# A change to a kernel

A Trainium2 kernel in raw Bass. Each change is traced through the code before it is run; then its result is given, and at the end why.

## The inputs

From the reference program:

~~~python
D_MODEL = 1024
BATCH = 1
SEQ = 512
DEPTH = 2
CTX_LEN = 256
GRID_W = 64
ROPE_BASE = 10000.0
Q_BLOCK = 128
EPS = 1e-6
NEG_INF = -1e30
MLA_HEADS = 8
MLA_Q_RANK = 384
MLA_KV_RANK = 256
MLA_NOPE = 64
MLA_ROPE = 32
MLA_V = 64
SWA_HEADS = 8
SWA_KV_HEADS = 2
SWA_HEAD_DIM = 64
WINDOW = 128
DIFF_HEADS = 8
DIFF_HALF = 64
DIFF_V = 128
N_EXPERTS = 64
N_GROUPS = 8
TOPK_GROUPS = 4
TOP_K = 8
EXPERT_FF = 256
SHARED_FF = 256
ROUTED_SCALE = 2.5
MOE_BLOCK = 128
EVEN_SPLITS = [MLA_Q_RANK, MLA_KV_RANK, MLA_ROPE, SWA_HEADS * SWA_HEAD_DIM,
               SWA_KV_HEADS * SWA_HEAD_DIM, SWA_KV_HEADS * SWA_HEAD_DIM]
EVEN_IN = sum(EVEN_SPLITS)
EVEN_OUT = MLA_HEADS * MLA_V + SWA_HEADS * SWA_HEAD_DIM
ODD_IN = DIFF_HEADS * (4 * DIFF_HALF + DIFF_V)
ODD_OUT = DIFF_HEADS * DIFF_V
N_EVEN = (DEPTH + 1) // 2
N_ODD = DEPTH // 2
kernel_name = 'hybrid_mla_swa_diffattn_moe_dit'
_drawn_inputs = setup_inputs
def setup_inputs(seed: int = 0) -> dict:
    key = jax.random.key(seed)
    ks = iter(jax.random.split(key, 32))
    D = D_MODEL
    def nrm(shape, scale=1.0):
        return jax.random.normal(next(ks), shape, jnp.float32) * scale
    def gain(shape):
        return 1.0 + nrm(shape, 0.02)
    return {
        'x': nrm((BATCH, SEQ, D)),
        'c': nrm((BATCH, D)),
        'ctx': nrm((BATCH, CTX_LEN, D)),
        'c_ctx': nrm((D,)),
        'w_ada': nrm((DEPTH, D, 6 * D), 0.5 * D ** -0.5),
        'b_ada': nrm((DEPTH, 6 * D), 0.02),
        'g_mix': gain((DEPTH, D)),
        'g_ffn': gain((DEPTH, D)),
        'wa_in': nrm((N_EVEN, D, EVEN_IN), D ** -0.5),
        'ga_q': gain((N_EVEN, MLA_Q_RANK)),
        'ga_kv': gain((N_EVEN, MLA_KV_RANK)),
        'wa_uq': nrm((N_EVEN, MLA_Q_RANK, MLA_HEADS * (MLA_NOPE + MLA_ROPE)), MLA_Q_RANK ** -0.5),
        'wa_ukv': nrm((N_EVEN, MLA_KV_RANK, MLA_HEADS * (MLA_NOPE + MLA_V)), MLA_KV_RANK ** -0.5),
        'wa_sink': nrm((N_EVEN, SWA_HEADS)),
        'wa_out': nrm((N_EVEN, EVEN_OUT, D), EVEN_OUT ** -0.5),
        'wc_in': nrm((N_ODD, D, ODD_IN), D ** -0.5),
        'lam_q1': nrm((N_ODD, DIFF_HALF), 0.1),
        'lam_k1': nrm((N_ODD, DIFF_HALF), 0.1),
        'lam_q2': nrm((N_ODD, DIFF_HALF), 0.1),
        'lam_k2': nrm((N_ODD, DIFF_HALF), 0.1),
        'gc_sub': gain((N_ODD, DIFF_V)),
        'wc_out': nrm((N_ODD, ODD_OUT, D), ODD_OUT ** -0.5),
        'w_router': nrm((DEPTH, D, N_EXPERTS), D ** -0.5),
        'b_router': nrm((DEPTH, N_EXPERTS), 0.01),
        'we_gate': nrm((DEPTH, N_EXPERTS, D, EXPERT_FF), D ** -0.5),
        'we_up': nrm((DEPTH, N_EXPERTS, D, EXPERT_FF), D ** -0.5),
        'we_down': nrm((DEPTH, N_EXPERTS, EXPERT_FF, D), EXPERT_FF ** -0.5),
        'ws_gate': nrm((DEPTH, D, SHARED_FF), D ** -0.5),
        'ws_up': nrm((DEPTH, D, SHARED_FF), D ** -0.5),
        'ws_down': nrm((DEPTH, SHARED_FF, D), SHARED_FF ** -0.5),
        'g_final': gain((D,)),
    }
def setup_inputs(seed=0):
    import zlib
    import numpy as np
    out = dict(_drawn_inputs(seed))
    spreads = {}
    factors = {'g_mix': 4.177,
     'ga_q': 8.0,
     'ga_kv': 5.122,
     'wa_sink': 8.0,
     'gc_sub': 4.933,
     'g_final': 2.775}
    for name, (base, spread) in spreads.items():
        noise = np.random.default_rng([zlib.crc32(name.encode()), seed]).standard_normal(out[name].shape)
        drawn = base * np.exp(spread * noise) if base else spread * noise
        out[name] = jnp.asarray(drawn.astype(out[name].dtype))
    for name, factor in factors.items():
        out[name] = (out[name] * factor).astype(out[name].dtype)
    return out
~~~

## The kernel

This version passes the check below. Parts that the changes do not touch are left out, as marked.

~~~python
from contextlib import ExitStack
import numpy as np
import concourse.bass as bass
from concourse import mybir
F32 = mybir.dt.float32
BF16 = mybir.dt.bfloat16
I32 = mybir.dt.int32
U32 = mybir.dt.uint32
F32R = mybir.dt.float32r
ALU = mybir.AluOpType
ACT = mybir.ActivationFunctionType
AX = mybir.AxisListType.X
P = 128
D = 1024
KD = D // P
SEQ, CTX = 512, 256
NL, NT = SEQ // P, (SEQ + CTX) // P
# ... lines 18 to 24 left out
DC = 4 * DHALF + DV
LAM_INIT = 0.8 - 0.6 * float(np.exp(-0.3))
EVEN_IN = QR + KVR + ROPE + SH * SD + 2 * SKV * SD
NE, NG, TOPG, TOPK, FF = 64, 8, 4, 8, 256
ROUTED = 2.5
KF = FF // P
FAR = 16384
CB = 32
RING = 5
XSLOT = RING - 1
# ... lines 35 to 40 left out
        self.rank = [p // 2 if p % 2 == 0 else NE - 1 - p // 2 for p in range(NE)]
# ... lines 42 to 66 left out
PLANS = [Plan(NT, [2, 6, 6] + [5] * 9 + [4] * 19 + [3] * 19 + [2] * 14),
         Plan(NL, [2] + [5] * 4 + [4] * 3 + [3] * 20 + [2] * 26 + [1] * 10)]
C_ID, C_U, C_ONE, C_MP, C_MN = 0, P, 2 * P, 3 * P, 4 * P
# ... lines 70 to 93 left out
    for l, plan in enumerate(PLANS):
# ... lines 95 to 111 left out
class Chain:
    def __init__(self, eng, sem):
        self.eng, self.sem, self.count = eng, sem, {}
    def __call__(self, ins, sem=None):
        sem = self.sem if sem is None else sem
# ... lines 117 to 119 left out
def product(nc, acc, terms, sem=None, start=True, stop=True):
# ... lines 121 to 124 left out
        ins = nc.tensor.matmul(acc, xl, wh, start=False, stop=(stop and i == n - 1))
    if sem is not None:
        ins.then_inc(sem, 1)
def build(nc, a, out):
    with ExitStack() as whole:
# ... lines 130 to 148 left out
        ident = cst[:, C_ID:C_ID + P]
# ... lines 150 to 174 left out
        def stage_front(t_, wq0):
            qmT, kmT, vM, qsT, ksT, vS = (t_[n] for n in ("qmT", "kmT", "vM", "qsT", "ksT", "vS"))
            QN, QUADS, RING = 2048, 6, 2
            STEPS = QUADS * KD
            with ExitStack() as ctx:
# ... lines 180 to 205 left out
                ring = [h[:, 2:4].rearrange("p t d -> p (t d)"), h[:, 4:6].rearrange("p t d -> p (t d)")]
# ... lines 207 to 209 left out
                s_rg = [sem(f"B_rg{i}") for i in range(RING)]
# ... lines 211 to 238 left out
                with nc.Block(no_gpsimd_drain=True) as block:
                    @block.sync
                    def _(sp):
# ... lines 242 to 275 left out
                        for i in range(KD, STEPS):
# ... lines 277 to 284 left out
                            if i - KD >= RING:
                                sp.wait_ge(s_stp, i - RING + 1)
                            sp.dma_start(ring[r], w_ada(i)).then_inc(s_rg[r], 16)
# ... lines 288 to 511 left out
                    def _(pe):
                        def turn(kind, t):
# ... lines 514 to 523 left out
                            elif kind == "C":
# ... lines 525 to 529 left out
                                for k in range(2):
                                    ins = nc.tensor.transpose(dst[:, 3 + k], v[:, k], ident)
                            elif kind == "QS":
                                pe.wait_ge(s_chev, call[3, t] + 1)
                                for j in range(SH // 2):
                                    nc.tensor.transpose(dst[:, j], qst[:, j].rearrange("p g d -> p (g d)"), ident)
                                ins = nc.tensor.transpose(dst[:, 4], kst[:], ident)
                            else:
                                pe.wait_ge(s_chev, call["Q1" if kind == "QM" else "K1", t] + 1)
                                x = qm if kind == "QM" else km
                                for i in range(MH):
                                    ins = nc.tensor.transpose(dst[0:MQ, i], x[:, i], ident)
                            ins.then_inc(s_tp, 1)
                        def step(i):
# ... lines 544 to 547 left out
                            else:
# ... lines 549 to 552 left out
                                pe.wait_ge(s_rg[(i - KD) % RING], 16 * ((i - KD) // RING + 1))
                                w = ring[(i - KD) % RING]
# ... lines 555 to 593 left out
                        for c in range(4):
                            ins = nc.tensor.transpose(psM[:, c * P:(c + 1) * P], mrow[:, c * P:(c + 1) * P], ident)
# ... lines 596 to 619 left out
        def stage_attend0(t_, o, fT, ahead):
# ... lines 621 to 641 left out
            with ExitStack() as ctx:
# ... lines 643 to 653 left out
                psS = ps(ctx, "C_psS", [P, 2, 1024])
# ... lines 655 to 666 left out
                with nc.Block(no_gpsimd_drain=True) as block:
# ... lines 668 to 683 left out
                    def _(pe):
                        def scores(i):
# ... lines 686 to 699 left out
                            if c0 < 512:
                                nc.tensor.matmul(psS[:, i % 2, c0:512], q, kT[:, ks[0] * P:ks[0] * P + 512 - c0], start=True, stop=not masks)
                            for n, (c, m) in enumerate(masks):
                                nc.tensor.matmul(psS[:, i % 2, c:c + P], ident_b[:], mask_b[:, m], start=False, stop=n == len(masks) - 1)
                            nc.tensor.matmul(psS[:, i % 2, 512:512 + CTX], q, kT[:, SEQ:], start=True, stop=True).then_inc(s_s, 1)
                        def turn(i):
# ... lines 706 to 710 left out
                            for b in range(n):
                                bank, c = place(n, b)
                                ins = nc.tensor.transpose(psP[:, bank, c], prob[:, i % 3, b * P:(b + 1) * P], ident)
                            ins.then_inc(s_t, 1)
                        def values(Q, part):
# ... lines 716 to 729 left out
                            if part == 3:
                                ins.then_inc(s_pv, 1)
                                pe.wait_ge(s_rs, Q + 1)
                                for x in range(2):
                                    ins = nc.tensor.transpose(psO[:, Q % 2, 1, x], rsum[:, Q % 2, 2 * x:2 * x + 2].rearrange("p s d -> p (s d)"), ident)
# ... lines 735 to 743 left out
                    def _(dve):
# ... lines 745 to 748 left out
                        def maximum(i):
# ... lines 750 to 753 left out
                            ins = V.tensor_reduce(m, psS[:, i % 2, c0:512 + CTX], AX, ALU.max, negate=True)
# ... lines 755 to 798 left out
                    def _(act):
                        for i in range(N + 8):
                            if i < N:
# ... lines 802 to 806 left out
                                nc.scalar.activation(prob[:, i % 3, 0:len(ks) * P], psS[:, i % 2, c0:512 + CTX], ACT.Exp,
                                                     bias=nmax[:, Q, u:u + 1], accum_out=ssum[:, Q, u:u + 1]).then_inc(s_e, 1)
                            if 2 <= i < N + 2:
# ... lines 810 to 816 left out
                                nc.scalar.activation(pT[:, Q % 2, s, f:n, x * P:(x + 1) * P], psP[:, 1, 0:n - f], ACT.Copy).then_inc(s_eva, 1)
# ... lines 818 to 821 left out
                            if i % 4 == 2 and 0 <= (i - 10) // 4 < NQ:
# ... lines 823 to 826 left out
                                nc.scalar.activation(bsum[:], psO[:, Q % 2, 1], ACT.Copy).then_inc(s_bs, 1)
        def shared_slot(o):
            x = o[:].rearrange("p t d -> p (t d)")
            return (x[:, 2 * D:].rearrange("p (m k n) -> p m k n", m=2, k=KD), x[:, 0:2 * D].rearrange("p (k n) -> p k n", k=KF))
        def raw_in(fT, k):
            return fT[:].rearrange("p k n -> p (k n)")[:, k * D:(k + 1) * D]
        def stage_out(l, nt, o, fT, lg, sel, su, w_out_in, gain_in, ahead):
            turned = gain_in is None
            oT = o[:].rearrange("p t d -> p (t d)").rearrange("p (c n) -> p c n", c=KD)
            with ExitStack() as ctx:
# ... lines 837 to 862 left out
                S = lambda n: sem(f"D{l}_{n}_s")
# ... lines 864 to 866 left out
                s_br, s_sig, s_sw, s_sgu = S("br"), S("sig"), [S("sw0"), S("sw1")], S("sgu")
# ... lines 868 to 878 left out
                with nc.Block(no_gpsimd_drain=True) as block:
                    @block.sync
                    def _(sp):
                        if gain_in is not None:
# ... lines 883 to 902 left out
                    def _(act):
                        link = Chain(act, s_act)
                        if gain_in is not None:
                            act.wait_ge(s_gs, 16)
                            link(nc.scalar.mul(gsub[:], gsub[:], 1.0 - LAM_INIT), s_gsm)
                        def evac(kind, t):
                            if kind == "O" and turned:
                                if t >= 2:
                                    act.wait_ge(s_y, t - 1)
                                nc.scalar.activation(oT_hi[:, t % 2], oT[:, :, t * P:(t + 1) * P], ACT.Copy).then_inc(s_oh, 1)
# ... lines 913 to 915 left out
                            if kind == "O":
                                for b in range(2):
                                    sl = slice(4 * b, 4 * b + 4)
                                    ins = nc.scalar.activation(oT_hi[:, t % 2, sl], psT[:, n % 2, sl], ACT.Copy, scale=gsub[:, 0:1])
                            else:
                                ins = nc.scalar.activation(fT[:, :, t * P:(t + 1) * P], psT[:, n % 2], ACT.Copy)
# ... lines 922 to 934 left out
                        for k in range(KD):
                            act.wait_ge(s_w[k], 16)
                            nc.scalar.activation(w_hi[:, k], w_raw[k], ACT.Copy).then_inc(s_wh, 1)
# ... lines 938 to 950 left out
                        act.wait_ge(s_sgu, 1)
                        nc.scalar.activation(su[:, 0, 0], psY[:, 0, 0:FF], ACT.Silu)
                        nc.scalar.activation(su[:, 1, 0], psY[:, 0, FF:2 * FF], ACT.Copy)
# ... lines 954 to 1042 left out
                    def _(pe):
                        def turn(kind, t):
# ... lines 1045 to 1054 left out
                            for k in range(KD):
                                ins = nc.tensor.transpose(psT[:, n % 2, k], v[:, k], ident)
# ... lines 1057 to 1059 left out
                        for t in range(nt + 1):
# ... lines 1061 to 1075 left out
                            if t == nt:
# ... lines 1077 to 1081 left out
                                ins.then_inc(s_sgu, 1)
# ... lines 1083 to 1095 left out
        def load_gate_up(eng, l, slot, e, landed):
            for m, name in enumerate(("we_gate", "we_up")):
                eng.dma_start(slot[0][:, m], a[name][l, bass.ds(e, 1)].rearrange("o (p k) n -> p (o k) n", p=P)).then_inc(landed, 16)
        def load_down(eng, l, slot, e, landed):
            eng.dma_start(slot[1], a["we_down"][l, bass.ds(e, 1)].rearrange("o (p k) n -> p (o k) n", p=P)).then_inc(landed, 16)
        def expert_of(eng, i):
            return eng.value_load(ctl_i[0:1, bass.ds(i, 1)], min_val=0, max_val=NE - 1)
        def stage_moe(l, nt, fT, lg, sel, su, o, raw):
            NB8 = nt * TOPK
            plan = PLANS[l]
# ... lines 1106 to 1119 stand in the diff
                        flat = fT[:].rearrange("p k n -> p (k n)")
                        slots.append((flat[:, 0:2 * KD * FF].rearrange("p (m k n) -> p m k n", m=2, k=KD),
                                      flat[:, 2 * KD * FF:].rearrange("p (k n) -> p k n", k=KF)))
                    elif s == SHARED:
                        slots.append(shared_slot(o))
                    elif s == RING:
                        slots.append((fT[:].rearrange("p k n -> p (k n)").rearrange("p (m k n) -> p m k n", m=2, k=KD),
                                      su.rearrange("p c u f -> p (c u f)").rearrange("p (k n) -> p k n", k=KF)))
                    else:
                        slots.append((T(f"gu{s}", [P, 2, KD, FF])[:], T(f"dn{s}", [P, KF, D])[:]))
                wgu, wd = slots[SHARED]
                wds = [wd] + ([T("wdc", [P, KF, D])[:]] if nv > 1 else [])
# ... lines 1132 to 1134 left out
                tmp = T("tmp", [P, max(XB * D, 2 * TOPK * 2 * TBL)])
                xb = tmp[:, 0:XB * D].rearrange("p (j d) -> p j d", j=XB)
# ... lines 1137 to 1140 left out
                hT = T("hT", [P, 2, KF, P])
                gi = T("gi", [P, 1], I32)
                si = T("si", [P, 1], I32)
                UPS = su.shape[2]
                sg, up = su[:, 0], su[:, 1]
# ... lines 1146 to 1177 left out
                psG = ps(ctx, f"E{l}_psG", [P, 2, 512])
                psH = ps(ctx, f"E{l}_psH", [P, 4, P])
                psY = ps(ctx, f"E{l}_psY", [P, 2, 512])
                psX = ps(ctx, f"E{l}_psX", [P, 2, 4, P])
# ... lines 1182 to 1187 stand in the diff
                s_ctl, s_free, s_tab, s_tmm, s_tbl, s_dve = (S(n) for n in ("ctl", "free", "tab", "tmm", "tbl", "dve"))
                s_lgu, s_ld = [S(f"lgu{s}") for s in range(ring)], [S(f"ld{s}") for s in range(ring)]
                s_xg, s_xd, s_bear = S("xg"), S("xd"), S("bear")
                s_x, s_sc = [S(f"x{j}") for j in range(XB)], [S("sc0"), S("sc1")]
# ... lines 1192 to 1196 left out
                s_raw = S("raw")
                def extras_of(eng):
                    return eng.value_load(ctl_i[0:1, NCTL:NCTL + 1], min_val=1, max_val=plan.extras)
                with nc.Block(no_gpsimd_drain=True) as block:
                    @block.sync
                    def _(sp):
                        sp.dma_start(wd, kview(a["ws_down"][l])).then_inc(s_wd_, 16)
                        for c in range(nv):
# ... lines 1205 to 1242 stand in the diff
                            if p > ring:
                                sp.wait_ge(s_dn, plan.last[p - 1 - ring] + 1)
                                load_down(sp, l, slots[(p - 1) % ring], before, s_ld[(p - 1) % ring])
                            before = e
                        sp.wait_ge(s_dn, plan.last[NE - 1 - ring] + 1)
                        load_down(sp, l, slots[(NE - 1) % ring], before, s_ld[(NE - 1) % ring])
                        if raw is not None:
                            sp.wait_ge(s_dn, plan.last[NE - ring] + 1)
                            x = raw[:].rearrange("p (h k n) -> p h k n", h=2, k=KD)
# ... lines 1252 to 1255 left out
                    def _(pool):
                        G = nc.gpsimd
                        def hidden(t):
                            if t >= 1:
                                pool.wait_ge(s_gc, t)
                            G.tensor_tensor(up[:, t % UPS], up[:, t % UPS], sg[:, t % UPS], ALU.mult).then_inc(s_hm, 1)
# ... lines 1262 to 1267 left out
                        def gather(g):
                            rows_in(g % XB, gat[:, g:g + 1], s_x[g % XB])
# ... lines 1270 to 1272 left out
                        if nv > 1:
                            G.tensor_tensor(wds[1], wd, bc(yb[:, 1], KF), ALU.mult).then_inc(s_fold, 1)
                            pool.wait_ge(s_fold, 1)
                        G.tensor_tensor(wd, wd, bc(yb[:, 0], KF), ALU.mult).then_inc(s_fold, 1)
                        for t in range(1, nt):
                            hidden(t)
                        pool.wait_ge(s_tbl, 1)
# ... lines 1280 to 1313 left out
                    def _(pe):
# ... lines 1315 to 1324 left out
                        def place_caps():
                            pe.wait_ge(s_at, 1)
                            nc.tensor.matmul(psN[:, 2 * NE:5 * NE], ones[0:NE], at[:, 0:3].rearrange("p c e -> p (c e)"), start=True, stop=True)
                            nc.tensor.matmul(psN[0:1, 5 * NE:6 * NE], idr[:], ident[0:NE, 0:NE], start=True, stop=True).then_inc(s_atr, 1)
                        def place_extras():
                            pe.wait_ge(s_id, 1)
                            nc.tensor.matmul(psN[0:1, 6 * NE:6 * NE + P], idc[:], ident, start=True, stop=True).then_inc(s_idr, 1)
                        def table(t):
                            pe.wait_ge(s_tab, t + 1)
                            for k in range(TOPK):
                                ins = nc.tensor.matmul(psS[:, 0:2 * TBL].rearrange("p (c n) -> p c n", c=2), onep[:, t % 2, k], pay[:, t % 2, k],
                                                       start=(t == 0 and k == 0), stop=(t == nt - 1 and k == TOPK - 1))
                            ins.then_inc(s_tmm, 1)
                        def shared_gate_up(t, k0=0, k1=KD):
                            if t >= 3 and k0 == 0:
                                pe.wait_ge(s_gc, t - 2)
                            for k in range(k0, k1):
                                ins = nc.tensor.matmul(psG[:, t % 2].rearrange("p (v f) -> p v f", v=2), fT[:, k, t * P:(t + 1) * P], wgu[:, :, k],
# ... lines 1343 to 1348 stand in the diff
                                pe.wait_ge(s_shT, t)
                            x = up[:, t % UPS].rearrange("q (p k) -> q k p", k=KF)
                            for k in range(KF):
                                ins = nc.tensor.transpose(psH[:, k], x[:, k], ident)
                            ins.then_inc(s_sht, 1)
                            pe.wait_ge(s_shT, t + 1)
                            if t == 0:
                                pe.wait_ge(s_fold, nv)
                                pe.wait_ge(s_free, 1)
                            if t >= 2:
                                pe.wait_ge(s_ha, t - 1)
                            y, w = psYs[t % 2], wds[0 if t < NL else 1]
                            for b in range(2):
                                for k in range(KF):
                                    ins = nc.tensor.matmul(y[:, b], hT[:, t % 2, k], w[:, k, b * 512:(b + 1) * 512], start=(k == 0), stop=(k == KF - 1))
                            ins.then_inc(s_sdn, 1)
                        def turn_rows(j, done):
                            x = xb[:, j].rearrange("q (p k) -> q k p", k=KD)
                            for k in range(KD):
                                ins = nc.tensor.transpose(psX[:, k // 4, k % 4], x[:, k], ident)
                            ins.then_inc(done, 1)
                        def gate_up(parts, done):
                            for k in range(KD):
                                for c, n, s in parts:
                                    ins = nc.tensor.matmul(psG[c:c + n, 0].rearrange("p (v f) -> p v f", v=2), xT[:, k, c:c + n], slots[s][0][:, :, k],
                                                           start=(k == 0), stop=(k == KD - 1))
                            ins.then_inc(done, 1)
                        def turn_hidden(done):
                            x = hh[:].rearrange("q (p k) -> q k p", k=KF)
                            for k in range(KF):
                                ins = nc.tensor.transpose(psH[:, k], x[:, k], ident)
                            ins.then_inc(done, 1)
                        def down(j, parts, done):
                            for n in range(2):
                                for k in range(KF):
                                    for c, w, s in parts:
                                        ins = nc.tensor.matmul(psY[c:c + w, n], hT[:, j, k, c:c + w], slots[s][1][:, k, n * 512:(n + 1) * 512],
                                                               start=(k == 0), stop=(k == KF - 1))
                            ins.then_inc(done, 1)
                        def rows_turned(g):
                            pe.wait_ge(s_x[g % XB], 16 * (g // XB) + 16)
                            turn_rows(g % XB, s_tx)
                        def parts_of(g):
# ... lines 1392 to 1398 stand in the diff
                                    else:
# ... lines 1400 to 1408 stand in the diff
                            if g == 0:
                                pe.wait_ge(e_end, 1)
                            else:
                                pe.wait_ge(s_y, g)
                            down(g % 2, parts_of(g), s_dn)
                        ranks()
                        if nt > NL:
                            shared_gate_up(1, 0, KD // 2)
                            place_ranks()
                            shared_gate_up(1, KD // 2, KD)
                            place_caps()
                            shared_gate_up(2, 0, KD // 2)
                            place_extras()
                            shared_gate_up(2, KD // 2, KD)
                            for t in range(nt):
                                shared_down(t)
                                if t + 3 < nt:
                                    shared_gate_up(t + 3)
                                if t < nt // 2:
                                    table(2 * t)
                                    table(2 * t + 1)
                        else:
# ... lines 1431 to 1449 stand in the diff
                            pe.wait_ge(e_xa, x + 1)
                            pe.wait_ge(e_xv, x + 1)
                            pe.wait_ge(s_xg, 32 * x + 32)
                            gate_up(whole, e_gu)
                            pe.wait_ge(e_mul, x + 1)
# ... lines 1455 to 1461 stand in the diff
                            if g >= 1:
                                pe.wait_ge(s_mul, g)
                                turn_hidden(s_ht)
                            pe.wait_ge(s_xa, g + 1)
# ... lines 1466 to 1475 stand in the diff
                    @block.scalar
                    def _(act):
                        def copies(t):
                            act.wait_ge(s_sgu, t)
                            if t >= UPS:
                                act.wait_ge(s_sht, t - UPS + 1)
                            nc.scalar.activation(sg[:, t % UPS], psG[:, t % 2, 0:FF], ACT.Silu)
                            nc.scalar.activation(up[:, t % UPS], psG[:, t % 2, FF:2 * FF], ACT.Copy).then_inc(s_gc, 1)
                        def shared_hidden(t):
                            act.wait_ge(s_sht, t + 1)
                            if t >= 2:
                                act.wait_ge(s_sdn, t - 1)
                            nc.scalar.activation(hT[:, t % 2], psH[:, 0:KF], ACT.Copy).then_inc(s_shT, 1)
                        def rows(done):
                            nc.scalar.activation(xT[:, 0:4], psX[:, 0], ACT.Copy).then_inc(done, 1)
                        def silu(done):
                            nc.scalar.activation(sil[:], psG[:, 0, 0:FF], ACT.Silu).then_inc(done, 1)
                        def hidden(j, done):
                            nc.scalar.activation(hT[:, j], psH[:, 0:KF], ACT.Copy).then_inc(done, 1)
                        def out_rows(j, i, done):
                            nc.scalar.activation(yb[:, j].rearrange("p (b n) -> p b n", b=2), psY[:], ACT.Copy, scale=wgt[:, i]).then_inc(done, 1)
# ... lines 1497 to 1508 left out
                        if nt > NL:
                            for t in range(1, UPS):
                                copies(t)
                            for t in range(nt):
                                shared_hidden(t)
                                if t + UPS < nt:
                                    copies(t + UPS)
# ... lines 1516 to 1523 stand in the diff
                            act.wait_ge(e_tx, x + 1)
                            rows(e_xa)
                            act.wait_ge(e_gu, x + 1)
                            silu(e_sil)
# ... lines 1528 to 1531 left out
                            out_rows(1, bass.ds(x + NGR, 1), e_y)
                        act.wait_ge(s_tx, 1)
                        rows(s_xa)
                        for g in range(NGR):
                            if g >= 1:
# ... lines 1537 to 1545 stand in the diff
                        out_of(NGR - 1)
                    @block.vector
                    def _(dve):
                        link = Chain(dve, s_dve)
                        V = nc.vector
                        def add_shared(t):
                            dve.wait_ge(s_sdn, t + 1)
                            x = h[:, t].rearrange("p (b n) -> p b n", b=2)
                            V.tensor_tensor(x, x, psYs[t % 2], ALU.add).then_inc(s_ha, 1)
# ... lines 1555 to 1564 left out
                        link(V.tensor_tensor_reduce(bst[:], key[:], ident[:, 0:NE], 1.0, 0.0, ALU.mult, ALU.add, kcol[:]))
                        link(V.tensor_scalar(over[:], key[0:NE], kcol[0:NE], None, ALU.is_lt), s_over)
                        dve.wait_ge(s_rank, 1)
                        rank = psN[0:NE, NE:2 * NE]
                        for c in range(3):
                            V.tensor_scalar(at[:, c], rank, iota, cst[0:NE, C_CAP + 3 * l + c:C_CAP + 3 * l + c + 1], ALU.is_equal, ALU.mult)
                        link(V.scalar_tensor_tensor(at[:, 3], rank, iota, eid[0:NE], ALU.is_equal, ALU.mult))
                        link(V.tensor_reduce(idr[:], at[:, 3], AX, ALU.add), s_at)
# ... lines 1573 to 1579 stand in the diff
                        link(V.tensor_scalar(xi[:, 0], bst[:], 0.0, float(P - 1), ALU.max, ALU.add))
                        link(V.tensor_scalar(xi[:, 1], xi[:, 0], 7, None, ALU.arith_shift_right))
                        link(V.tensor_copy(nx[:], xi[:, 1]))
                        link(V.tensor_tensor_scan(bend[:], ones[:, 0:NE], nx[:], 0.0, ALU.mult, ALU.add))
                        V.tensor_scalar(ctl_i[0:1, NCTL:NCTL + 1], bend[0:1, NE - 1:NE], 1.0, None, ALU.max)
# ... lines 1585 to 1626 left out
                            link(V.tensor_tensor(pay[:, t % 2, :, 1], oneb, bcl(w8f[:, c], TBL), ALU.mult), s_tab)
                            if nt > NL and t % 2 == 1:
                                add_shared(t // 2)
                        dve.wait_ge(s_tmm, nt)
                        link(V.tensor_scalar(rowi[:], psS[:, 0:TBL], float(nt * P * TOPK), None, ALU.add))
# ... lines 1632 to 1639 stand in the diff
                            V.tensor_tensor(hh[:], sil[:], psG[:, 0, FF:2 * FF], ALU.mult).then_inc(done, 1)
                        m = extras_of(dve)
                        with dve.Fori(0, m) as x:
                            dve.wait_ge(e_tx, x + 1)
                            rows(e_xv)
# ... lines 1645 to 1647 left out
                        rows(s_xv)
                        for g in range(NGR):
                            dve.wait_ge(s_sil, g + 1)
                            product(s_mul)
# ... lines 1652 to 1657 stand in the diff
                S = lambda n: sem(f"H_{n}_s")
                T = lambda n, shape, dt=F32: sb(ctx, f"H_{n}", shape, dt)
                rows = T("rows", [P, NL, PIECES, 2, D])
                y = [rows[:, t] for t in range(NL)]
# ... lines 1662 to 1672 left out
                with nc.Block(no_gpsimd_drain=True) as block:
# ... lines 1674 to 1684 left out
                    def _(pe):
                        for t in range(NL):
                            if t >= 2:
                                pe.wait_ge(s_acc, 2 * (t - 1))
                            for n in range(PIECES - ON_PE, PIECES):
                                pe.wait_ge(s_y[PIECES * t + n], 16)
                                for b in range(2):
                                    for k in range(2):
                                        ins = nc.tensor.matmul(psA[:, t % 2, b], ident, y[t][:, n, k, b * 512:(b + 1) * 512],
# ... lines 1694 to 1732 left out
        def stage_mix1(o, raw):
            with ExitStack() as ctx:
                S = lambda n: sem(f"I_{n}_s")
                T = lambda n, shape, dt=F32: sb(ctx, f"I_{n}", shape, dt)
# ... lines 1737 to 1740 left out
                w_raw = raw[:, 6 * NT * P:].rearrange("p (u k n) -> p u k n", u=RAW, n=DC)
                w_hi = T("w_hi", [P, 2, KD, DC], F32R)
                w_lo = T("w_lo", [P, 2, KD, DC], F32R)
                RING = 3
                ring = T("ring", [P, RING, 2, D])
                qk01 = raw[:, 0:4 * NT * P].rearrange("p (u m n) -> p u m n", u=2, m=2)
                vv01 = raw[:, 4 * NT * P:6 * NT * P].rearrange("p (u s d) -> p u s d", u=2, d=DV)
# ... lines 1748 to 1760 left out
                flat = ring[:].rearrange("p r k d -> p (r k d)")
# ... lines 1762 to 1770 left out
                psS = ps(ctx, "I_psS", [P, 2, 1024])
# ... lines 1772 to 1774 left out
                psT = psS[:, 0].rearrange("p (k n) -> p k n", k=KD)
                psO = psV[:, 2]
                s_y, s_m, s_af = [S(f"y{i}") for i in range(RING)], S("m"), S("af")
# ... lines 1778 to 1796 left out
                def piece_of(hd, i):
                    n = KD // WS * DC
                    if hd < EARLY:
                        x = raw[:, (WS * hd + i) * n:(WS * hd + i + 1) * n]
                    elif entry(hd, i) is None:
# ... lines 1802 to 1805 left out
                def product_of(n):
                    return psS[:, 1] if n < EARLY * NT and n % 2 else psC[:]
# ... lines 1808 to 1811 left out
                with nc.Block(no_gpsimd_drain=True) as block:
                    @block.sync
                    def _(sp):
                        def weights(hd, pieces=range(WS)):
                            for i in pieces:
# ... lines 1817 to 1819 left out
                                if g is None:
# ... lines 1821 to 1825 left out
                        def rows(g):
                            if g >= RING:
                                sp.wait_ge(s_yf, g - RING + 1)
                            k = slice(g % 4 * 2, g % 4 * 2 + 2)
                            sp.dma_start(ring[:, g % RING], rows_of[g // 4, :, k]).then_inc(s_y[g % RING], 16)
                        for g in range(RING):
# ... lines 1832 to 1834 left out
                        for g in range(RING, 3 * 4):
# ... lines 1836 to 1843 left out
                    def _(pe):
# ... lines 1845 to 1868 left out
                        def turn_qk(hd, s, valued):
# ... lines 1870 to 1875 left out
                            if s < NL:
                                nc.tensor.transpose(psV[:, 0], qk[:, n % 2, 0:2].rearrange("p m d -> p (m d)"), ident)
                            nc.tensor.transpose(psV[:, 1], qk[:, n % 2, 2:4].rearrange("p m d -> p (m d)"), ident).then_inc(s_tr, 1)
                        def scores(u):
# ... lines 1880 to 1889 left out
                            for c in (slice(0, 512), slice(512, 768)):
                                for m in range(2):
                                    ins = nc.tensor.matmul(psS[:, m, c], q[m], k[m][:, c], start=True, stop=True)
                                    if c.start:
                                        ins.then_inc(s_s, 1)
                        def turn(u):
# ... lines 1896 to 1898 left out
                            for b in range(NT):
                                ins = nc.tensor.transpose(psP[:, b], prob[:, u % 2, 0, b * P:(b + 1) * P], ident)
# ... lines 1901 to 1922 left out
                        for u, fresh in steps:
# ... lines 1924 to 1927 left out
                            if left is not None:
# ... lines 1929 to 1940 left out
                        stay_busy(psS[:, 0, 0:512], 9)
                    @block.vector
                    def _(dve):
# ... lines 1944 to 1949 left out
                        def arrived(g):
                            dve.wait_ge(s_y[g % RING], 16 * (g // RING + 1))
                            return ring[:, g % RING]
# ... lines 1953 to 1969 left out
                        def normed(t):
# ... lines 1971 to 1974 left out
                            V.tensor_scalar(diag[:, t % 2], ident, st[:, t, 2:3], None, ALU.mult).then_inc(s_a, 1)
# ... lines 1976 to 1999 left out
                        def maximum(u):
                            for m in range(2):
# ... lines 2002 to 2004 left out
                                link(V.tensor_reduce(nmax[:, u % 2, m:m + 1], psS[:, m, 0:NT * P], AX, ALU.max, negate=True), s_nm)
# ... lines 2006 to 2076 left out
                    def _(act):
                        link = Chain(act, s_act)
                        def split_high(hd, i):
                            g = entry(hd, i) if hd >= EARLY else 0
                            if g is None:
# ... lines 2082 to 2087 left out
                            nc.scalar.activation(w_hi[:, hd % 2, k], piece_of(hd, i), ACT.Copy).then_inc(s_wh, 1)
# ... lines 2089 to 2092 left out
                        def high(t):
# ... lines 2094 to 2102 left out
                            nc.scalar.activation(aT_hi[:, :, t * P:(t + 1) * P], tmp, ACT.Copy).then_inc(s_thi, 1)
                        def copy_v(hd, s):
# ... lines 2105 to 2109 left out
                            nc.scalar.activation(vv[hd % 3][:, s], product_of(n)[:, 4 * DHALF:DC], ACT.Copy).then_inc(s_pra, 1)
                        def copy_qk(hd, s):
# ... lines 2112 to 2115 left out
                            if s < NL:
                                nc.scalar.activation(qkT[hd % 3][:, 0, s * P:(s + 1) * P], psV[:, 0], ACT.Copy, scale=float(DHALF) ** -0.5)
                            nc.scalar.activation(qkT[hd % 3][:, 1, s * P:(s + 1) * P], psV[:, 1], ACT.Copy).then_inc(s_tre, 1)
                        def exps(u):
                            if u >= 2:
                                act.wait_ge(s_t, u - 1)
                            for m in range(2):
                                act.wait_ge(s_nm, 2 * u + m + 1)
                                nc.scalar.activation(prob[:, u % 2, m], psS[:, m, 0:NT * P], ACT.Exp, bias=nmax[:, u % 2, m:m + 1],
                                                     accum_out=ssum[:, u % 2, m:m + 1]).then_inc(s_e, 1)
                        def evac(u):
# ... lines 2127 to 2129 left out
                            nc.scalar.activation(pT[:, u % 2], psP[:, 0:NT], ACT.Copy).then_inc(s_eva, 1)
# ... lines 2131 to 2157 left out
                        for u, fresh in steps:
# ... lines 2159 to 2162 left out
                            if left is not None:
# ... lines 2164 to 2184 left out
        with ExitStack() as right:
# ... lines 2186 to 2200 left out
            raw = sb(across, "raw", [P, 2 * KD * DC])
            stage_moe(0, NT, fT, lg, sel, su, o, raw)
            end_stage()
        with ExitStack() as right:
            o = sb(right, "o1", [P, NT, D], side="right")
            stage_mix1(o, raw)
# ... lines 2207 to 2235 left out
~~~

## The check

Each version is built for the chip and then run in the instruction-level simulator with its race detector on. The run must end, and the outputs must be finite and agree with the reference within bounds. A version can fail by a data race, a semaphore race, a deadlock, NaN or inf, wrong values, a read of memory that it has not written, or a refusal by the build. The simulator fills memory that was never written with NaN and refuses most reads of bytes that still belong to an earlier tile. The race detector takes semaphore waits and drains, with what follows from them, as order. Queue order serves between TensorE's matmuls and transposes, except in the row-tile case below; on another engine it does not order a compute instruction's write after an earlier compute instruction's read, whatever the distance. It also counts as data races, when nothing orders them, two engines on one PSUM bank and 32-partition quadrant, reads included; two matmuls from different row tiles of one tiling mode into one bank and quadrant; and two Pool instructions in which different Q7 cores both read or both write the same 16 partitions, the cores being counted from each operand's start partition. A wait on an engine's compute instruction covers its earlier compute instructions. Most reads of SBUF or PSUM bytes last written under another tensor's name are refused, padding included.

## Change 1, to the kernel above

~~~diff
--- before.py
+++ after.py
@@ -1106,14 +1106,16 @@
             TBL, NX = plan.table, plan.extras + 1
             NGR, runs = plan.groups, plan.runs
             nv = 2 if nt > NL else 1
-            SHARED, XB = 3, 3
+            XB = 3
+            SHARED, XS = (3, XSLOT) if nt > NL else (4, 3)
+            LATER = nt if nt > NL else 2
             ring = RING if nt > NL else RING + 1
             with ExitStack() as ctx:
                 S = lambda n: sem(f"E{l}_{n}_s")
                 T = lambda n, shape, dt=F32: sb(ctx, f"E{l}_{n}", shape, dt)
                 slots = []
                 for s in range(ring):
-                    if s == XSLOT and raw is not None:
+                    if s == XS and raw is not None:
                         slots.append((raw[:, 0:2 * KD * FF].rearrange("p (m k n) -> p m k n", m=2, k=KD),
                                       raw[:, 2 * KD * FF:].rearrange("p (k n) -> p k n", k=KF)))
                     elif s == 2 and nt > NL:
@@ -1182,6 +1184,9 @@
                 psS = ps(ctx, f"E{l}_psS", [P, 512])
                 psK, psN = (psX[:, i].rearrange("p k n -> p (k n)") for i in range(2))
                 psYs = [psX[:].rearrange("p b k n -> p b (k n)"), psY[:]]
+                if LATER < nt:
+                    hTl = T("hTl", [P, KF, P])
+                    psL = [psG[:, 1], psS[:]]
                 s_wd_, s_gt, s_fold = S("wd_"), S("gt"), S("fold")
                 s_sgu, s_gc, s_hm, s_sht, s_shT, s_sdn, s_ha = S("sgu"), S("gc"), S("hm"), S("sht"), S("shT"), S("sdn"), S("ha")
                 s_rk, s_over, s_rank, s_at, s_atr, s_id, s_idr = (S(n) for n in ("rk", "over", "rank", "at", "atr", "id", "idr"))
@@ -1205,38 +1210,39 @@
                             sp.dma_start(yb[:, c], mod_rows(l, c, 5)).then_inc(s_gt, 16)
                         sp.wait_ge(s_ctl, 1)
                         e = expert_of(sp, NE)
-                        load_gate_up(sp, l, slots[XSLOT], e, s_xg)
-                        load_down(sp, l, slots[XSLOT], e, s_xd)
-                        for p in range(2):
+                        load_gate_up(sp, l, slots[XS], e, s_xg)
+                        load_down(sp, l, slots[XS], e, s_xd)
+                        for p in range(3):
                             e = expert_of(sp, plan.rank[p])
+                            if p == 2 and nt > NL:
+                                sp.wait_ge(s_sgu, nt - 1)
                             load_gate_up(sp, l, slots[p], e, s_lgu[p])
                             load_down(sp, l, slots[p], e, s_ld[p])
-                        e = expert_of(sp, plan.rank[2])
-                        if nt > NL:
-                            sp.wait_ge(s_sgu, nt - 1)
-                        load_gate_up(sp, l, slots[2], e, s_lgu[2])
-                        load_down(sp, l, slots[2], e, s_ld[2])
                         e = expert_of(sp, plan.rank[SHARED])
                         sp.wait_ge(s_sgu, nt - 1)
                         load_gate_up(sp, l, slots[SHARED], e, s_lgu[SHARED])
                         if ring > RING:
                             more = expert_of(sp, plan.rank[RING])
                             load_gate_up(sp, l, slots[RING], more, s_lgu[RING])
-                            sp.wait_ge(s_sht, nt)
-                            load_down(sp, l, slots[RING], more, s_ld[RING])
-                        sp.wait_ge(s_sdn, nt)
-                        load_down(sp, l, slots[SHARED], e, s_ld[SHARED])
+                        if LATER == nt:
+                            sp.wait_ge(s_sdn, nt)
+                            load_down(sp, l, slots[SHARED], e, s_ld[SHARED])
+                        held_back = e
                         m = extras_of(sp)
                         with sp.Fori(0, m) as x:
                             e = expert_of(sp, x + (NE + 1))
                             sp.wait_ge(e_gu, x + 1)
                             sp.sem_inc(s_bear, 1)
-                            load_gate_up(sp, l, slots[XSLOT], e, s_xg)
+                            load_gate_up(sp, l, slots[XS], e, s_xg)
                             sp.wait_ge(e_dn, x + 1)
                             sp.sem_inc(s_bear, 1)
-                            load_down(sp, l, slots[XSLOT], e, s_xd)
+                            load_down(sp, l, slots[XS], e, s_xd)
                         before = None
                         for p in range(ring, NE):
+                            if p == ring + 2 and LATER < nt:
+                                sp.wait_ge(s_sdn, nt)
+                                load_down(sp, l, slots[SHARED], held_back, s_ld[SHARED])
+                                load_down(sp, l, slots[RING], more, s_ld[RING])
                             s, e = p % ring, expert_of(sp, plan.rank[p])
                             sp.wait_ge(s_gu, plan.last[p - ring] + 1)
                             load_gate_up(sp, l, slots[s], e, s_lgu[s])
@@ -1343,6 +1349,23 @@
                                                        start=(k == 0), stop=(k == KD - 1))
                             if k1 == KD:
                                 ins.then_inc(s_sgu, 1)
+                        def later_turned(t):
+                            pe.wait_ge(s_hm, t + 1)
+                            pe.wait_ge(s_shT, t)
+                            x = up[:, t % UPS].rearrange("q (p k) -> q k p", k=KF)
+                            for k in range(KF):
+                                ins = nc.tensor.transpose(psH[:, KF + k], x[:, k], ident)
+                            ins.then_inc(s_sht, 1)
+                        def later_down(t):
+                            pe.wait_ge(s_shT, t + 1)
+                            pe.wait_ge(s_gc, nt - 1)
+                            pe.wait_ge(s_tbl, 1)
+                            if t > LATER:
+                                pe.wait_ge(s_ha, t)
+                            for b in range(2):
+                                for k in range(KF):
+                                    ins = nc.tensor.matmul(psL[b], hTl[:, k], wd[:, k, b * 512:(b + 1) * 512], start=(k == 0), stop=(k == KF - 1))
+                            ins.then_inc(s_sdn, 1)
                         def shared_down(t):
                             pe.wait_ge(s_hm, t + 1)
                             if t >= 1:
@@ -1392,7 +1415,7 @@
                             return [(c, n, p % ring) for c, n, p in runs[g]]
                         def landed(g, m):
                             for p in sorted({p for _, _, p in runs[g]}):
-                                if p == XSLOT:
+                                if p == XS:
                                     if m == 0:
                                         pe.wait_ge(s_xg, 32 * xs + 32)
                                         pe.sem_inc(s_bear, 1)
@@ -1400,9 +1423,9 @@
                                         pe.wait_ge(s_xd, 16 * xs + 16)
                                         pe.sem_inc(s_bear, 1)
                                 elif m == 0:
-                                    pe.wait_ge(s_lgu[p % ring], 32 * ((p - (p % ring == XSLOT) * ring) // ring + 1))
+                                    pe.wait_ge(s_lgu[p % ring], 32 * ((p - (p % ring == XS) * ring) // ring + 1))
                                 else:
-                                    pe.wait_ge(s_ld[p % ring], 16 * ((p - (p % ring == XSLOT) * ring) // ring + 1))
+                                    pe.wait_ge(s_ld[p % ring], 16 * ((p - (p % ring == XS) * ring) // ring + 1))
                         def down_of(g):
                             pe.wait_ge(s_hT, g + 1)
                             landed(g, 1)
@@ -1431,19 +1454,21 @@
                             place_ranks()
                             place_caps()
                             place_extras()
-                            for t in range(1, nt):
-                                shared_gate_up(t)
+                            shared_gate_up(1)
+                            shared_gate_up(2)
+                            shared_gate_up(3, 0, 2)
                             table(0)
+                            shared_gate_up(3, 2, 6)
                             table(1)
-                            shared_down(0)
+                            shared_gate_up(3, 6, KD)
                             table(2)
                             table(3)
-                            for t in range(1, nt):
+                            for t in range(LATER):
                                 shared_down(t)
-                        whole = [(0, P, XSLOT)]
+                        whole = [(0, P, XS)]
                         pe.wait_ge(s_ctl, 1)
                         xs = extras_of(pe)
-                        pe.wait_ge(s_ha, nt - 1)
+                        pe.wait_ge(s_ha, LATER - 1)
                         with pe.Fori(0, xs) as x:
                             pe.wait_ge(e_x, 16 * x + 16)
                             turn_rows(2, e_tx)
@@ -1455,7 +1480,7 @@
                             turn_hidden(e_ht)
                             pe.wait_ge(e_hT, x + 1)
                             pe.wait_ge(s_xd, 16 * x + 16)
-                            pe.wait_ge(s_ha, nt)
+                            pe.wait_ge(s_ha, LATER)
                             down(0, whole, e_dn)
                         rows_turned(0)
                         for g in range(NGR):
@@ -1466,10 +1491,16 @@
                             pe.wait_ge(s_xv, g + 1)
                             landed(g, 0)
                             gate_up(parts_of(g), s_gu)
+                            if LATER + g < nt and g == 0:
+                                later_turned(LATER)
                             if g + 1 < NGR:
                                 rows_turned(g + 1)
+                            if LATER + g < nt and g > 0:
+                                later_turned(LATER + g)
                             if g >= 1:
                                 down_of(g - 1)
+                            if LATER + g < nt:
+                                later_down(LATER + g)
                         pe.wait_ge(s_mul, NGR)
                         turn_hidden(s_ht)
                         down_of(NGR - 1)
@@ -1516,8 +1547,13 @@
                         else:
                             for t in range(1, nt):
                                 copies(t)
-                            for t in range(nt):
+                            for t in range(LATER):
                                 shared_hidden(t)
+                        def later_hidden(t):
+                            act.wait_ge(s_sht, t + 1)
+                            if t > LATER:
+                                act.wait_ge(s_sdn, t)
+                            nc.scalar.activation(hTl[:], psH[:, KF:2 * KF], ACT.Copy).then_inc(s_shT, 1)
                         act.wait_ge(s_ctl, 1)
                         m = extras_of(act)
                         with act.Fori(0, m) as x:
@@ -1537,9 +1573,13 @@
                                 hidden_of(g - 1)
                             act.wait_ge(s_gu, g + 1)
                             silu(s_sil)
+                            if LATER + g < nt and g == 0:
+                                later_hidden(LATER)
                             if g + 1 < NGR:
                                 act.wait_ge(s_tx, g + 2)
                                 rows(s_xa)
+                            if LATER + g < nt and g > 0:
+                                later_hidden(LATER + g)
                             if g >= 1:
                                 out_of(g - 1)
                         hidden_of(NGR - 1)
@@ -1573,7 +1613,7 @@
                         dve.wait_ge(s_atr, 1)
                         base, cap, ends = (tab[:, c] for c in range(3))
                         V.tensor_copy(ctl_i[0:1, 0:NE], psN[0:1, 5 * NE:6 * NE])
-                        next_rank = 5 * NE + plan.rank[XSLOT]
+                        next_rank = 5 * NE + plan.rank[XS]
                         V.tensor_scalar(ex4[:], psN[0:1, next_rank:next_rank + 1], -float(NE), None, ALU.add)
                         link(V.tensor_copy(tab[:].rearrange("p c e -> p (c e)"), psN[:, 2 * NE:5 * NE]))
                         link(V.tensor_tensor(bst[:], count, cap, ALU.subtract))
@@ -1632,8 +1672,12 @@
                         V.tensor_copy(sca[:], rowi[:])
                         V.tensor_scalar(gat[:], rowi[:], 3, None, ALU.arith_shift_right)
                         link(V.tensor_copy(wgt[:], psS[:, TBL:2 * TBL]), s_tbl)
-                        for t in range(nt // 2 if nt > NL else 0, nt):
+                        for t in range(nt // 2 if nt > NL else 0, LATER):
                             add_shared(t)
+                        def add_later(t):
+                            dve.wait_ge(s_sdn, t + 1)
+                            V.tensor_tensor(h[:, t, 0:512], h[:, t, 0:512], psL[0], ALU.add)
+                            V.tensor_tensor(h[:, t, 512:1024], h[:, t, 512:1024], psL[1], ALU.add).then_inc(s_ha, 1)
                         def rows(done):
                             V.tensor_copy(xT[:, 4:8], psX[:, 1]).then_inc(done, 1)
                         def product(done):
@@ -1652,6 +1696,8 @@
                             if g + 1 < NGR:
                                 dve.wait_ge(s_tx, g + 2)
                                 rows(s_xv)
+                            if LATER + g < nt:
+                                add_later(LATER + g)
         def stage_last():
             PIECES, ON_PE = TOPK // 2, 2
             with ExitStack() as ctx:
~~~

### Trace

1. The hunks, in order.
   - Setup: `SHARED, XS = (3, XSLOT) if nt > NL else (4, 3)`, `LATER` = 2 for layer 1 (nt = 4, ring = 6) and 6 for layer 0.
   - The `raw` slot test uses XS.
   - New `hTl` (SBUF) and `psL = [psG[:, 1], psS[:]]`.
   - Sync loads: slots 0 to 2 in one loop, XS for extras, and the down halves of slots SHARED and RING held back to p = ring + 2.
   - PE: new `later_turned` (writes `psH[:, KF:]`) and `later_down` (writes psL); `landed` uses XS.
   - PE tables interleaved with gate/up of t = 3; `s_ha` thresholds use LATER; later calls in the group loop.
   - ACT: `later_hidden`, with its calls placed in the group loop.
   - DVE: `next_rank` uses XS; `add_shared` stops at LATER; new `add_later`.

2. Layer 0. LATER = nt = 6, so every `LATER + g < nt` is false, `hTl` is not made, and XS = 4, SHARED = 3 as before. In the load loop p = 2 keeps its `s_sgu` wait, placed after `expert_of`. The SHARED down load keeps `s_sdn >= nt`. Nothing new runs there.

3. Layer 1 slot numbers. Does any rank get two homes or none? Positions 0, 1, 2 load into slots 0 to 2, position 4 into slot 4, position 5 into slot 5; position 3 rides the extras stream, and `next_rank = 5 * NE + plan.rank[XS]` follows it. For p = 9, slot 3: `32 * ((9 - 6) // 6 + 1)` = 32, the first `s_lgu[3]` load. For p = 10, slot 4: 32 * 2, its second. The counts agree.

4. Held-back down loads. Slot 5's down half lies in `su`, whose `up` is still read by `later_turned`. The loads sit behind `sp.wait_ge(s_sdn, nt)`. `s_sdn` takes t = 0, 1 from `shared_down` and 2, 3 from `later_down`, so 4 means both transposes and both matmuls are done; `wd` in slot 4 is covered likewise. Can this cycle? Before it, p = 6 and p = 7 wait on `s_gu` and on `s_dn` for positions 0 and 1. The caps list gives position 0 (`plan.rank[0]` = 0) two 32-row blocks and position 1 (`plan.rank[1]` = 63) one. The group layout is in left-out lines; if it is linear, those positions both end in group 0, and `s_sdn` = 4 comes at g = 1. Positions 4 and 5 would then first need their down halves at g = 3 and g = 4. No cycle appears.

5. PE front part. `shared_gate_up(3, 0, 2)` waits `s_gc >= 1`, then accumulates in bank `psG[:, 1]`, while `table` accumulates in `psS`. Different banks; `start` is `k == 0` in each group, so the interleaving clears no bits. `s_sgu` increments only when `k1 == KD`: three in all, matching `nt - 1`.

6. Extras. `s_ha >= LATER - 1` = 1 frees psX, which is `psYs[0]`, and `s_ha >= 2` frees psY. `add_shared(0)` and `add_shared(1)` supply them before the DVE loop, and they need only `s_sdn` 1 and 2. That closes.

7. psL. `later_down(2)`: ACT's last read of `psG[:, 1]` is `copies(3)`, covered by `s_gc >= nt - 1` = 3. DVE's last read of `psS` is the `wgt` copy that signals `s_tbl`. `later_down(3)` waits `s_ha >= 3`, which `add_later(2)` raises after its second read. `hTl`: `later_hidden(3)` waits `s_sdn >= 3`. `hTl` is written in full by ACT under its own name before PE reads it. `psL[0]` and `psL[1]` are each [P, 512], one bank.

8. Deadlock in the group loop. At g = 0: PE does gate_up, `later_turned(2)` (`s_hm` 3, `s_shT` 2), `rows_turned(1)`, `later_down(2)`. ACT: silu, `later_hidden(2)` (`s_sht` 3), rows. DVE: product, rows, `add_later(2)` (`s_sdn` 3). At g = 1: PE does turn_hidden, gate_up, `rows_turned(2)`, `later_turned(3)`, `down_of(0)`, `later_down(3)`. ACT: `hidden_of(0)`, silu, rows, `later_hidden(3)`, `out_of(0)`. Every wait is met by something earlier in this order.

9. psH. It is `[P, 4, P]` float32: 4 * 128 * 4 = 2048 bytes, one bank. `psH[:, 0:KF]` and `psH[:, KF:]` share that bank and all four quadrants. The Trainium skill says of PSUM that two engines on the same bank and quadrant collide even at disjoint columns, with no arbitration. So every ACT read of one half must be ordered against every PE write of the other.

10. `later_turned(2)` at g = 0. Earlier ACT reads of psH are `shared_hidden(0..1)`, covered by `pe.wait_ge(s_shT, t)` with t = 2, and the extras' hidden, covered by `pe.wait_ge(e_hT, x + 1)`. ACT's next read is `later_hidden(2)` itself, after `s_sht` 3. PE's next psH write is `turn_hidden` at g = 1, behind `later_down(2)`'s `s_shT >= 3`. Closed.

11. `later_turned(3)` at g = 1. PE first waits `s_mul >= 1` and runs `turn_hidden(s_ht)`, writing `psH[:, 0:2]`. ACT then does `hidden_of(0)`, whose copy reads `psH[:, 0:KF]` and raises `s_hT` to 1. Is that read ordered before PE writes `psH[:, 2:4]`? The PE waits between the two transposes are:
    - `s_xa >= 2` and `s_xv >= 2`, raised by ACT's and DVE's `rows` at g = 0; ACT's comes on its queue before `hidden_of(0)`, and so does the silu behind `s_sil >= 1`, for which DVE had waited;
    - `landed(1, 0)`, weight DMAs;
    - `s_x[2]` in `rows_turned(2)`, a gather's DMA;
    - `s_hm >= 4`, Pool's shared product, which needs `s_gc` 3;
    - `s_shT >= 3`, raised by `later_hidden(2)` at g = 0, also before `hidden_of(0)`.

    The wait that covers the read, `pe.wait_ge(s_hT, g + 1)`, is the first line of `down_of(0)`, which stands after `later_turned(3)`.

12. Could a left-out line order it? The body of `hidden_of` is left out, but its copy must follow `s_ht` 1, raised by the PE transpose just before. Pool's gather code is left out too; the gather for group 2 fills `xb[2]`, and nothing printed ties it to ACT's copy for group 0. Nor is the opposite order made: `hidden_of(0)` does not need `s_sht` 4, and on ACT it precedes `later_hidden(3)`. Placing the call after `rows_turned` for g > 0 gives the copy time, not a semaphore edge.

13. Remaining places. `later_hidden(3)` reads psH before PE's `turn_hidden` at g = 2, held by `later_down(3)`'s `s_shT >= 4`. `add_later` writes h with DVE from one PSUM input each, which is legal. SBUF growth is `hTl`, 1 KiB per partition; the total cannot be formed.

14. Weighing: slot numbering, psL, hTl and the waits' progress hold. The one open place is PE's `later_turned(3)` write against ACT's `hidden_of(0)` read in the single psH bank, unordered by any printed wait. A detector that works by order should report it as a PSUM bank race.

Verdict before the run: it fails with a data race (chance of passing: 8 in 100).

### Result

The version failed with a data race.

~~~text
PsumBankConflict: PSUM bank conflict (core 0): PE WRITE(E1_psH) and the earlier Activation READ(E1_psH) both use PSUM bank 2, partitions 0-31, and nothing orders them: the earlier instruction is Activation instruction #1018 and engine PE is only synchronized with Activation instructions through #1017.
Prior Instruction I-20555 : ACT Activation wait:S[E1_ht_s]>=1 out=[dt.float32@E1_hT_set:[[512, 128], [1, 256]]] in=[dt.float32@E1_psH_set:[[512, 128], [1, 256]], 0, 1, 0] func=ActivationFunctionType.Copy  update:S[E1_hT_s]++1
Current Instruction I-18307 :  PE Matmult wait:S[E1_shT_s]>=3 out=[dt.float32@E1_psH_set+256:[[512, 128], [1, 128]]] in=[dt.float32@cst_set:[[1614, 128], [1, 128]], dt.float32@h_set+5888:[[6144, 128], [2, 128]]] start_tensor_calc=True stop_tensor_calc=True is_transpose=True tile_size=(128, 128) tile_position=(0, 0) 
~~~

## Trying a fix

Step 11 found this fault: PE's transpose into `E1_psH_set+256` is `later_turned(3)`, waiting only `s_shT >= 3`, and ACT's read raising `E1_hT_s` is `hidden_of(0)`. PE knows ACT through #1017; the read is #1018. The repair must put `s_hT >= 1` before that transpose.

~~~diff
--- before.py
+++ after.py
@@ -1497,4 +1497,5 @@
                                 rows_turned(g + 1)
                             if LATER + g < nt and g > 0:
+                                pe.wait_ge(s_hT, g)
                                 later_turned(LATER + g)
                             if g >= 1:
~~~

With g = 1 the new wait needs `s_hT` 1. PE's `turn_hidden(s_ht)` has already fed `hidden_of(0)`, which ACT runs before `later_hidden(3)`, so no cycle appears. `down_of(0)` asks for the same count later, and `s_hT` 2 needs a later PE transpose, so no increment races with the wait. No memory is added. The remaining risk is a second fault hidden behind this stop, in the held-back loads, psL or left-out lines. Chance of passing: 84 in 100.

The patched version passed the check.

The run confirms that the patched version builds, ends, and shows no race and no wrong value; it was not run on a chip. The patch cures the fault and gives up only the overlap of `later_turned(3)` with ACT's `hidden_of(0)`. The cause's "waiting only `s_shT >= 3`" is false: `pe.wait_ge(s_hm, t + 1)` stands there too. Its "must" is too strong: a wait for `s_sil >= 2`, which ACT raises after that read, would order the transpose as well.

## Why change 1 failed

Two engines that use one PSUM bank and quadrant need an order even at disjoint columns. Before the change only `turn_hidden` wrote `psH` in the group loop, and each such write from g = 2 on came after the `s_hT` wait in `down_of(g - 2)`; the new write went in ahead of that wait.

The Trainium skill's PSUM page says the hardware does not arbitrate such a collision: it raises `PSUM_COLLISION`, and colliding reads mostly return wrong data. A chip run that overlaps the two would be harmed (not run).

The trace in hindsight. The forecast was right. Step 11 decided it, and step 9's bank size, 4 × 128 × 4 = 2048, recounts correctly, as does step 3's `s_lgu[3]` threshold of 32. Step 4 is false in a detail: it has p = 6 and p = 7 wait on `s_dn` for positions 0 and 1, but under `if p > ring` p = 6 waits on no `s_dn` and p = 7 on position 0's only; position 1's is waited for at p = 8, after the held-back loads. One wait fewer before those loads does not hurt its conclusion. Step 5 is false in one detail too: `table` has `start=(t == 0 and k == 0)`, not `k == 0` in each call; its conclusion holds, since the two accumulations lie in different banks. Step 4 rested on an assumed group layout ("if it is linear"), step 12 on the left-out body of `hidden_of` and Pool's gather. The message settles step 12 for the PE and ACT pair. The failing run stopped there; the patched version ran to its end, which bears out step 4's and step 8's finding of no deadlock and shows that the SBUF total left open in step 13 fits.

To carry over. When a change puts a second user into the free half of a PSUM tile, compute whether both halves share a bank and a quadrant; if they do, look for a wait that orders each engine's access to one half against the other engine's access to the other.
